# A change to a kernel

A Trainium2 kernel in raw Bass for eight cores. Each change is traced through the code before it is run; then its result is given, and at the end why.

## The inputs

From the reference program:

~~~python
D_MODEL = 2048
BATCH = 4
SEQ = 4096
DEPTH = 1
MIX_WIDTH = D_MODEL
HEAD_DIM = 128
ATTN_WIDTH = MIX_WIDTH // 2
ATTN_HEADS = ATTN_WIDTH // HEAD_DIM
POOL_WIDTH = MIX_WIDTH - ATTN_WIDTH
POOL_WINDOWS = (2, 4, 8, 16)
POOL_GROUPS = len(POOL_WINDOWS)
POOL_GROUP_WIDTH = POOL_WIDTH // POOL_GROUPS
IN_WIDTH = 3 * ATTN_WIDTH + POOL_WIDTH
MOBA_BLOCK = 256
MOBA_TOPK = 3
Q_CHUNK = 64
REL_BUCKETS = 32
REL_MAX_DIST = 1024
D_FF = 256 * ((8 * D_MODEL // 3 + 255) // 256)
CONV_WIDTH = 3
EPS = 1e-6
NEG = -1e30
def setup_inputs(seed: int = 0) -> dict:
    key = jax.random.key(seed)
    ks = jax.random.split(key, 16)
    f32 = jnp.float32
    nrm = lambda k, shape, s: jax.random.normal(k, shape, f32) * s
    return {
        'x': nrm(ks[0], (BATCH, SEQ, D_MODEL), 1.0),
        'attn_norm_g': 1.0 + nrm(ks[1], (DEPTH, D_MODEL), 0.02),
        'w_in': nrm(ks[2], (DEPTH, D_MODEL, IN_WIDTH), D_MODEL ** -0.5),
        'q_norm_g': 1.0 + nrm(ks[3], (DEPTH, HEAD_DIM), 0.02),
        'k_norm_g': 1.0 + nrm(ks[4], (DEPTH, HEAD_DIM), 0.02),
        'rel_bias': nrm(ks[5], (ATTN_HEADS, REL_BUCKETS), 0.5),
        'pool_w': nrm(ks[6], (DEPTH, POOL_GROUPS, POOL_GROUP_WIDTH, POOL_GROUP_WIDTH), POOL_GROUP_WIDTH ** -0.5),
        'pool_scale': 1.0 + nrm(ks[7], (DEPTH, POOL_WIDTH), 0.1),
        'w_out': nrm(ks[8], (DEPTH, MIX_WIDTH, D_MODEL), MIX_WIDTH ** -0.5),
        'ffn_norm_g': 1.0 + nrm(ks[9], (DEPTH, D_MODEL), 0.02),
        'w_up': nrm(ks[10], (DEPTH, D_MODEL, 2 * D_FF), D_MODEL ** -0.5),
        'conv_w': nrm(ks[11], (DEPTH, CONV_WIDTH, 2 * D_FF), CONV_WIDTH ** -0.5),
        'conv_b': nrm(ks[12], (DEPTH, 2 * D_FF), 0.01),
        'w_down': nrm(ks[13], (DEPTH, D_FF, D_MODEL), D_FF ** -0.5),
    }
~~~

## The kernel

This version passes the check below. Parts that the changes do not touch are left out, as marked.

~~~python
import math
import numpy as np
import concourse.bass as bass
import concourse.mybir as mybir
from contextlib import ExitStack
from concourse.bass_utils import run_bass_kernel_spmd
F32 = mybir.dt.float32
BF16 = mybir.dt.bfloat16
AF = mybir.ActivationFunctionType
ALU = mybir.AluOpType
AX = mybir.AxisListType
D = 2048
S = 4096
HD = 128
NH = 8
DFF = 5632
NJ = DFF // 128
EPS = 1e-6
BIG = 32768.0
NWIN = 4
HALO = 17
HW = HALO + 512
SEG = 514
NQT = 17
QTW = NQT * 128
NQ = 4 * 512 + 8
NSEG = 2
GW = 512
GU = NSEG * SEG
CH = 343
GC = 3 * CH
RC = (2, 516)
STRIP = 1920
NKH = 28
def WS(s):
    return 512 + 1024 * s
def build_program():
    nc = bass.Bass("TRN2", target_bir_lowering=False)
    pe, act, dve, pool, sp = nc.tensor, nc.scalar, nc.vector, nc.gpsimd, nc.sync
    def din(name, shape, dt=F32):
        return nc.dram_tensor(name, list(shape), dt, kind="ExternalInput").ap()
# ... lines 42 to 56 left out
    strip_d = din("strip", [NH, 128, STRIP])
# ... lines 58 to 63 left out
    out_d = nc.dram_tensor("out", [16, 128, 2048], F32, kind="ExternalOutput").ap()
    kT_s = nc.dram_tensor("kT_s", [NH, 128, S], BF16, kind="Internal").ap()
    qT_s = nc.dram_tensor("qT_s", [NH, 128, NQ], BF16, kind="Internal").ap()
    v_s = nc.dram_tensor("v_s", [NH, 128, 32, 128], BF16, kind="Internal").ap()
    strip_s = nc.dram_tensor("strip_s", [NH, 128, STRIP], BF16, kind="Internal").ap()
    mk_s = nc.dram_tensor("mk_s", [NH, 4, 16, 512], BF16, kind="Internal").ap()
    mkh_s = nc.dram_tensor("mkh_s", [NH, 16, 8], BF16, kind="Internal").ap()
    mT_s = nc.dram_tensor("mT_s", [6, 128, 8, CH], BF16, kind="Internal").ap()
    x1_s = nc.dram_tensor("x1_s", [24, 128, 4, CH], F32, kind="Internal").ap()
    hn2_s = nc.dram_tensor("hn2_s", [12, 128, 4, CH], BF16, kind="Internal").ap()
    top = ExitStack()
    uid = [0]
    def sb(name, shape, dt, stack=top):
        uid[0] += 1
        return stack.enter_context(nc.sbuf_tensor("sb%d_%s" % (uid[0], name), list(shape), dt))
    def sem(name, stack=top):
        return stack.enter_context(nc.semaphore(name))
    pp = [top.enter_context(nc.psum_tensor("pp%d" % i, [128, 1024], F32)) for i in range(4)]
    ppb = [p.bitcast(BF16) for p in pp]
    ps = [pp[b // 2][:, 512 * (b % 2):512 * (b % 2) + 512] for b in range(8)]
    ps7b = ppb[3][:, 1024:2048]
    ones_b = sb("ones_b", [128, 128], BF16)
# ... lines 86 to 97 left out
    nb31 = sb("nb31", [128, 8], F32)
    base = (nc.sbuf_base + 31) // 32 * 32
    def at(name, shape, dt, off):
        return nc.alloc_sbuf_tensor_at(name, list(shape), dt, offset=base + off)
# ... lines 102 to 119 left out
    def load_constants():
        sp.dma_start(out=gqk[:], in_=gqk_d).then_inc(d_cs, 16)
        sp.dma_start(out=pscale[:], in_=pscale_d).then_inc(d_cs, 16)
        sp.dma_start(out=bias31[:], in_=bias31_d).then_inc(d_cs, 16)
        sp.dma_start(out=flag[:], in_=flag_d).then_inc(d_cs, 16)
        sp.dma_start(out=g2T[:], in_=g2T_d).then_inc(d_cs, 16)
        sp.dma_start(out=cw[:], in_=cw_d).then_inc(d_cs, 16)
        sp.dma_start(out=cb[:], in_=cb_d).then_inc(d_cs, 16)
    dve.memset(ones_b[:], 1.0).then_inc(s_one, 1)
    dve.memset(epsc[:], EPS).then_inc(s_one, 1)
    dve.memset(zcol[:], 0.0).then_inc(s_one, 1)
    s_stage = sem("s_stage")
    nstage = [0]
    def stage_end():
        nstage[0] += 1
        for e in (pe, act, dve, pool, sp):
            e.drain().then_inc(s_stage, 1)
        for e in (pe, act, dve, pool, sp):
            e.wait_ge(s_stage, 5 * nstage[0])
    def stage1():
        hnO = at("hnO", [128, 16, NWIN * HW], BF16, 0)
        W = [at("W%d" % i, [128, 4, 16, 128], BF16, 67712 + 16384 * i) for i in range(4)]
# ... lines 142 to 148 left out
        sqx = [at("sqx%d" % i, [128, 4, 256], BF16, 199808 + 2048 * i) for i in range(2)]
# ... lines 150 to 168 left out
        poolw_b = at("poolw_b", [128, 4, 2, 256], BF16, 178048)
        d_x = [sem("d_x%d" % i) for i in range(8)]
        d_w = [sem("d_w%d" % i) for i in range(16)]
        d_stg = [sem("d_stg%d" % i) for i in range(3)]
        d_vst = [sem("d_vst%d" % i) for i in range(2)]
        d_mst = [sem("d_mst%d" % i) for i in range(2)]
        raw = at("raw", [128, 480], F32, 206720)
        sx = at("sx", [128, 480], BF16, 208640)
        d_bl, d_bs = sem("d_bl"), sem("d_bs")
        s_bs = sem("s_bs")
        d_late, d_pw = sem("d_late"), sem("d_pw")
        s_sx = sem("s_sx")
        s_ss = sem("s_ss")
        s_rx = sem("s_rx")
        s_hn = sem("s_hn")
        s_cp = sem("s_cp")
        s_mm = sem("s_mm")
        s_evd = sem("s_evd")
        s_eva = sem("s_eva")
# ... lines 188 to 205 left out
        extra = {}
        def after(U, st):
            extra.setdefault(U, []).append(st)
        def plan_norm(c, t_sq, t_rs, t_hn):
            for a in range(2):
                i = 2 * c + a
                for p in range(4):
                    after(t_sq[a][p], ("sq", i, p))
                    after(t_sq[a][p] + 1, ("ss", i, p))
                after(t_rs[a], ("rs", i))
                for p in range(4):
                    after(t_hn[a][p], ("hn", i, p))
                if i + 2 < 16:
                    after(t_hn[a][3], ("x", i + 2))
            if c % 2 == 0:
                after(t_hn[1][3], ("cp", c // 2))
        plan_norm(1, ((2, 2, 3, 3), (4, 4, 5, 5)), (4, 6), ((4, 4, 5, 5), (6, 6, 7, 7)))
        plan_norm(2, (range(18, 22), range(22, 26)), (22, 26), ((24, 24, 25, 25), (27, 28, 29, 30)))
        for c in range(3, 8):
            B = 32 + 16 * (c - 3)
            plan_norm(c, (range(B + 1, B + 5), range(B + 5, B + 9)), (B + 5, B + 9),
                      (range(B + 6, B + 10), range(B + 10, B + 14)))
        steps += [("x", 0), ("x", 1), ("w", 0)]
        for a in range(2):
            for p in range(4):
                steps += [("sq", a, p), ("ss", a, p)]
            steps.append(("rs", a))
            steps += [("hn", a, p) for p in range(4)] + [("x", 2 + a)]
        steps += [("w", 1), ("cp", 0), ("w", 2), ("w", 3)]
        for j in range(32):
            after(16 + 3 * j, ("bl", j))
            after(18 + 3 * j, ("bs", j))
        u = 0
        last_u = {}
        pend = None
        def flush():
            if pend is not None:
                steps.append(pend)
# ... lines 244 to 315 left out
        NA = n_a
        n_d = 0
        dve_at = {}
        for st in steps:
# ... lines 320 to 322 left out
        def unit_read(e, v):
            if ev[v][0] == "d":
                e.wait_ge(s_evd, dve_at[v])
            else:
                e.wait_ge(s_eva, ev[v][1])
        def hn_of(c):
            return hnX[:, :, :] if c % 2 == 0 else hnO[:, :, HW * (c // 2) + HALO:HW * (c // 2) + HW]
        def prog_sp():
            for st in steps:
# ... lines 332 to 354 left out
                        sp.dma_start(out=v_s[4 * si:4 * si + 4, :, 4 * c:4 * c + 4, :].rearrange("h p t d -> p h (t d)"),
                                     in_=vst[vn % 2][:].rearrange("p h t d -> p h (t d)")).then_inc(d_vst[vn % 2], 16)
                elif st[0] == "bl":
                    j = st[1]
                    if j:
                        sp.wait_ge(s_bs, j)
                    sp.dma_start(out=raw[:], in_=strip_d[j // 4, :, 480 * (j % 4):480 * (j % 4) + 480]).then_inc(d_bl, 16)
                elif st[0] == "bs":
                    j = st[1]
                    sp.wait_ge(s_bs, j + 1)
                    sp.dma_start(out=strip_s[j // 4, :, 480 * (j % 4):480 * (j % 4) + 480], in_=sx[:]).then_inc(d_bs, 16)
                elif st[0] == "late":
                    sp.wait_ge(s_mm, last_u[6, 3] + 1)
                    sp.wait_ge(s_cp, 4)
                    sp.dma_start(out=gmask[:], in_=gmask_d).then_inc(d_late, 16)
                    sp.dma_start(out=own[:], in_=own_d).then_inc(d_late, 16)
                    sp.dma_start(out=corr[:], in_=corr_d).then_inc(d_late, 16)
# ... lines 372 to 378 left out
                elif st[0] == "ready":
# ... lines 380 to 384 left out
                        sp.wait_ge(d_mst[i], 192)
                        sp.wait_ge(d_vst[i], 128)
                    sp.wait_ge(d_qs[0], 16)
                    sp.dma_start(out=kTh[0][:], in_=kT_s[0]).then_inc(d_k[0], 16)
                    sp.dma_start(out=vh[0][:, :, 0:128], in_=v_s[0]).then_inc(d_v[0], 16)
                    sp.dma_start(out=qTh[0][:], in_=qT_s[0]).then_inc(d_q[0], 16)
                    sp.wait_ge(d_bs, 512)
                    sp.dma_start(out=strip[0][:], in_=strip_s[0]).then_inc(d_st[0], 16)
                elif st[0] == "mask":
                    h = st[1]
                    sp.wait_ge(s_mc, h + 1)
                    sp.dma_start(out=mk_s[h].rearrange("(a s) n q -> (s n q) a", a=2).rearrange("(p q) a -> p a q", q=128),
                                 in_=mkT[h % 2][:]).then_inc(d_mk[h % 2], 16)
                    sp.dma_start(out=mkh_s[h], in_=mkh[h % 2][0:16, :]).then_inc(d_mk[h % 2], 16)
        def prog_pool():
            pool.dma_start(out=ident_b[:], in_=ident_d).then_inc(d_cp, 16)
            for st in steps:
                if st[0] == "w":
                    x = st[1]
                    if x == 0:
                        pool.wait_ge(d_x[7], 16)
                    elif x == 2:
                        pool.wait_ge(d_x[7], 32)
                    elif x >= 4:
                        pool.wait_ge(s_mm, last_u[7, x - 4] + 1)
                    for a in range(4):
                        src = w_v[x - 2, :, 4 * a:4 * a + 4, :] if x in (2, 3) else w_kpq[x if x < 2 else x - 2, :, a, :, :]
                        dst = Wv[x - 2][:, 4 * a:4 * a + 4, :] if x in (2, 3) else W[x % 4][:, a, :, :]
                        pool.dma_start(out=dst, in_=src).then_inc(d_w[4 * (x % 4) + a], 16)
                elif st[0] == "cp":
                    s = st[1]
                    pool.wait_ge(s_hn, 8 * (2 * s + 1))
                    pool.tensor_copy(out=hnO[:, :, HW * s:HW * s + HALO], in_=hnX[:, :, 512 - HALO:512]).then_inc(s_cp, 1)
                elif st[0] == "late":
                    pool.wait_ge(s_hn, 64)
                    pool.dma_start(out=poolw_b[:], in_=pool_w.rearrange("g (kh p) c -> p g kh c", p=128)).then_inc(d_pw, 16)
        def prog_pe():
            pe.wait_ge(s_one, 3)
            for st in steps:
                if st[0] == "ss":
                    _, i, p = st
                    pe.wait_ge(s_sx, 4 * i + p + 1)
                    if p == 0 and i >= 2:
                        pe.wait_ge(s_rx, 2 * (i - 2) + 1)
                    for b in range(4):
                        ins = pe.matmul(ps[6][:, 256 * (i % 2):256 * (i % 2) + 256], ones_b[:], sqx[p % 2][:, b, :],
                                        start=(p == 0 and b == 0), stop=(p == 3 and b == 3))
                    ins.then_inc(s_ss, 1)
                elif st[0] in ("k", "v", "p", "q"):
                    u = st[1]
                    if u >= 4:
                        unit_read(pe, u - 4)
                    bank = u % 4
# ... lines 438 to 487 left out
                elif st[0] == "qk":
# ... lines 489 to 491 left out
                    if kq >= 2:
                        pe.wait_ge(s_rd, kq - 1)
                    pe.matmul(ps[4 + kq % 2][:, 0:w], ones_b[:], sqb[kq % 2][:, 0:w], start=True, stop=True).then_inc(s_rot, 1)
                elif st[0] == "gate":
                    h = st[1]
# ... lines 497 to 514 left out
        for st in steps:
            if st[0] == "qk" and st[4] == 12:
                q_done[st[3]] = dve_at[st[1]]
        def prog_act():
            act.wait_ge(s_one, 3)
            for st in steps:
                if st[0] == "sq":
# ... lines 522 to 524 left out
                    if k >= 2:
                        act.wait_ge(s_ss, k - 1)
                    act.activation(out=sqx[p % 2][:], in_=xr[i % 2][:, 4 * p:4 * p + 4, :], func=AF.Square).then_inc(s_sx, 1)
                elif st[0] == "rs":
                    i = st[1]
# ... lines 530 to 532 left out
                    act.activation(out=xrs[i % 2][:], in_=ps[6][:, 256 * (i % 2):256 * (i % 2) + 256], func=AF.Ln,
                                   bias=epsc[:], scale=1.0 / D).then_inc(s_rx, 1)
                    act.wait_ge(s_rx, 2 * i + 1)
                    act.activation(out=xrs[i % 2][:], in_=xrs[i % 2][:], func=AF.Exp, bias=zcol[:], scale=-0.5
                                   ).then_inc(s_rx, 1)
                elif st[0] in ("k", "q"):
                    u, kq = st[1:3]
                    w = 8 if st[0] == "q" and st[4] == 4 else 512
                    act.wait_ge(s_mm, u + 1)
                    if kq >= 2:
                        act.wait_ge(s_rot, kq - 1)
                    act.activation(out=sqb[kq % 2][:, 0:w], in_=ps[u % 4][:, 0:w], func=AF.Square).then_inc(s_sq, 1)
                elif st[0] == "qk":
                    _, u, kq, h, c, _ = st
# ... lines 547 to 550 left out
                    act.activation(out=rr[kq % 2][:, 0:w], in_=ps[4 + kq % 2][:, 0:w], func=AF.Ln, bias=epsc[:],
                                   scale=1.0 / HD).then_inc(s_rd, 1)
                    act.wait_ge(s_rd, kq + 1)
                    act.activation(out=rr[kq % 2][:, 0:w], in_=rr[kq % 2][:, 0:w], func=AF.Exp, bias=zcol[:],
                                   scale=-0.5).then_inc(s_rr, 1)
                elif st[0] == "p":
                    _, u, t, n, na = st
# ... lines 558 to 561 left out
                    if n < 2:
                        act.activation(out=pT[t % 2][:, n, HALO:HW], in_=ps[u % 4][:], func=AF.Copy).then_inc(s_eva, 1)
                    else:
                        act.activation(out=pT[t % 2][:, :, 0:HALO],
                                       in_=ps[u % 4][:, 0:2 * HALO].rearrange("p (s c) -> p s c", s=2),
                                       func=AF.Copy).then_inc(s_eva, 1)
                elif st[0] == "po":
                    _, u, gi, n, na = st
# ... lines 570 to 574 left out
                    act.activation(out=mst[k % 2][:, half, :], in_=ps[u % 4][:, 0:CH], func=AF.Identity, bias=zcol[:],
                                   scale=pscale[:, 2 * g + half:2 * g + half + 1]).then_inc(s_eva, 1)
                elif st[0] == "mask":
                    h = st[1]
# ... lines 579 to 581 left out
                    act.activation(out=mkT[h % 2][:].rearrange("p a q -> p (a q)"), in_=ps7b[:, 544:800], func=AF.Copy)
                    act.activation(out=mkh[h % 2][0:16, :], in_=ps7b[0:16, 800:808], func=AF.Copy).then_inc(s_mc, 1)
                elif st[0] == "bs":
                    j = st[1]
                    act.wait_ge(d_bl, 16 * (j + 1))
                    if j == 0:
                        act.wait_ge(s_gqs, 2)
                    else:
                        act.wait_ge(d_bs, 16 * j)
                    act.activation(out=sx[:], in_=raw[:], func=AF.Exp, bias=nb31[:, j // 4:j // 4 + 1], scale=1.0
                                   ).then_inc(s_bs, 1)
        u_of_kq = {kq: u for u, kq in kq_of_u.items()}
        def prog_dve():
            def scales():
                dve.wait_ge(d_cs, 112)
                dve.tensor_scalar(out=gqs[:], in0=gqk[:, 0:1], scalar1=float(HD ** -0.5), scalar2=None,
                                  op0=ALU.mult).then_inc(s_gqs, 1)
                dve.tensor_scalar(out=nb31[:], in0=bias31[:], scalar1=-1.0, scalar2=None, op0=ALU.mult).then_inc(s_gqs, 1)
                dve.wait_ge(s_gqs, 2)
            dve.wait_ge(d_g1, 16)
            n_pd = 0
            for st in steps:
                if st[0] == "hn":
                    _, i, p = st
                    c, t0 = i // 2, 256 * (i % 2)
                    dve.wait_ge(s_rx, 2 * i + 2)
                    if c % 2 == 0 and c and i % 2 == 0 and p == 0:
                        dve.wait_ge(s_mm, last_u[c - 2, 3] + 1)
# ... lines 610 to 617 left out
                elif st[0] == "qk":
# ... lines 619 to 622 left out
                    if c < 8:
# ... lines 624 to 629 left out
                        dve.tensor_reduce(out=kmf[:, h, 2 * c:2 * c + 2], in_=stg[kq % 3][:].rearrange("p (n k) -> p n k", n=2),
                                          axis=AX.X, op=ALU.add).then_inc(s_km, 1)
                    else:
                        n = c - 8
# ... lines 634 to 712 left out
        for st in steps:
# ... lines 714 to 720 left out
    def stage2():
# ... lines 722 to 731 left out
        PT = [at("PT%d" % i, [128, 1024], BF16, 199808 + 2048 * i) for i in range(4)]
# ... lines 733 to 765 left out
        NP = len(pairs)
        first_pair[NH] = NP
        def width(m):
            _, s, n, tiles, _ = pairs[m]
            return tiles[1][1] + 512 - tiles[1][2]
# ... lines 771 to 776 left out
        ring = []
        def use(kind, k):
            ring.append((kind, k))
            return len(ring) - 1
        r_of = {}
        def scores_ahead(m):
            while len(r_of) < min(m + 4, NP):
                if len(ring) >= 3:
                    kind, k = ring[-3]
                    ready = {"ex": k, "hx": first_pair[min(k, NH - 1)] + 30, "hc": first_pair[min(k, NH - 1)] + 35, "tc": last_of.get(k, 0) + 4}[kind]
                    if ready > m:
                        return
                j = len(r_of)
                r_of[j] = use("ex", j)
                steps.append(("sc", j, r_of[j]))
# ... lines 792 to 824 left out
        for st in steps:
# ... lines 826 to 832 left out
        for st in steps:
# ... lines 834 to 839 left out
        def ring_free(r):
            if r < 3:
                return
            kind, k = ring[r - 3]
            if kind == "ex":
                pe.wait_ge(s_ex, ex_at[k])
            elif kind == "hx":
                pe.wait_ge(s_ex, hx_at[k])
            elif kind == "tc":
                pe.wait_ge(s_tc, k + 1)
            else:
                pe.wait_ge(s_hc, 2 * k + 2)
        def col(s):
            return GC * (s // 2) + SEG * (s % 2)
        def load_rows(h, s):
            n = 4 * s + 3
            sp.wait_ge(d_mk[h % 2], 32 * (h // 2 + 1))
            sp.dma_start(out=mrow[s][:].rearrange("p n q -> p (n q)"),
                         in_=mk_s[h, s, 0:n, :].rearrange("n q -> (n q)").unsqueeze(0).to_broadcast([128, 512 * n])
                         ).then_inc(d_mr[s], 16)
        def halves(t):
            return t[:].rearrange("p (a q) -> p a q", a=2)
        def near_bias(h, x0):
            a = strip[h % 2][:, x0:x0 + 512]
            return bass.AP(a.tensor, a.offset, [a.ap[0], [128, 2], [1, 512]])
# ... lines 865 to 904 left out
        def prog_pool():
            for st in steps:
                if st[0] == "wo" and st[1] < 16:
                    cc = st[1]
                    pool.wait_ge(s_pv, st[2])
                    pool.dma_start(out=wo_sb[:, cc, :], in_=w_out_v[:, cc, :]).then_inc(d_wo, 16)
        def prog_pe():
            pe.wait_ge(s_vz, 6)
            for st in steps:
                if st[0] == "sc":
                    _, m, r = st
                    h, s, n, tiles, near = pairs[m]
                    i = h % 2
                    if m == first_pair[h]:
                        pe.wait_ge(d_k[i], 16 * (h // 2 + 1))
                        pe.wait_ge(d_q[i], 16 * (h // 2 + 1))
                    ring_free(r)
                    for kt, o, q0 in tiles:
                        ins = pe.matmul(pp[r % 3][:, o:o + 512 - q0], kTh[i][:, 128 * kt:128 * kt + 128],
                                        qTh[i][:, 512 * s + q0:512 * s + 512], start=True, stop=True)
                    ins.then_inc(s_sc, 1)
                elif st[0] == "un":
                    m = st[1]
                    h, s, n, tiles, near = pairs[m]
                    i, f = h % 2, 4 * h + s
                    if m == first_pair[h]:
                        pe.wait_ge(d_v[i], 16 * (h // 2 + 1))
                    pe.wait_ge(s_dv, dv_end[m])
                    for a, (kt, o, q0) in enumerate(tiles):
                        for t in range(q0 // 128, 4):
                            first = m in slot_first and a == 0 and t % 2 == 0
                            if first and f:
                                pe.wait_ge(s_nr, 3 * f - 1 + t // 2)
                            last = a == 1 and (t == 1 and m in bank6_end or t == 3 and m in slot_end)
                            ins = pe.matmul(acc[:, t // 2, t % 2, :], PT[m % 4][:, o + 128 * t - q0:o + 128 * t - q0 + 128],
                                            vh[i][:, kt, 0:129], start=first, stop=last)
                    ins.then_inc(s_pv, 1)
                elif st[0] == "tp":
                    _, f, r = st
                    pe.wait_ge(s_nr, 3 * f + 3)
                    ring_free(r)
                    for t in range(4):
                        ins = pe.transpose(ppb[r % 3][:, 128 * t:128 * t + 128], on[f % 2][:, t, :], ident_b[:])
                    ins.then_inc(s_tp, 1)
                elif st[0] == "hq":
                    _, h, r = st
                    i = h % 2
                    ring_free(r)
                    for kt in range(NKH):
                        ins = pe.matmul(pp[r % 3][:, 8 * kt:8 * kt + 8], kTh[i][:, 128 * kt:128 * kt + 128],
                                        qTh[i][:, 2048:2056], start=True, stop=True)
                    ins.then_inc(s_sc, 1)
                elif st[0] == "hv":
                    _, h, r = st
                    i = h % 2
                    ring_free(r)
                    pe.wait_ge(s_hd, 5 * h + 5)
                    for kt in range(NKH):
                        pe.matmul(pp[r % 3][:, 0:8], vh[i][:, kt, 0:128], PTh[i][:, 8 * kt:8 * kt + 8],
                                  start=(kt == 0), stop=(kt == NKH - 1))
                    pe.matmul(pp[r % 3][:, 512:520], ones_b[:], hsb[:], start=True, stop=True).then_inc(s_hv, 1)
# ... lines 966 to 993 left out
        def prog_dve():
# ... lines 995 to 1000 left out
            for st in steps:
                if st[0] == "un":
                    m = st[1]
                    h, s, n, tiles, near = pairs[m]
                    P = PT[m % 4]
# ... lines 1006 to 1050 left out
                elif st[0] == "hx":
                    h = st[1]
                    i = h % 2
                    P = PTh[i]
# ... lines 1055 to 1086 left out
    def tail():
        gT = at("gT", [128, NJ, 1024], BF16, 0)
        sg = [at("sg%d" % i, [128, NSEG, GW], F32, 90112 + 4096 * i) for i in range(2)]
        H = at("H", [128, 16, GC], BF16, 109952)
# ... lines 1091 to 1093 left out
        cur = [o]
        def ring(name, n, shape, dt):
            size = up32(int(np.prod(shape[1:])) * (4 if dt is F32 else 2))
            tiles = [at("%s%d" % (name, i), shape, dt, cur[0] + size * i) for i in range(n)]
            cur[0] += size * n
            return tiles
# ... lines 1100 to 1104 left out
        rt = ring("rt", 4, [128, GC], F32)
        x1_v = x1_s.rearrange("(g n q) p b c -> g n q p b c", g=2, n=3)
        cur[0] = o
        x1r = ring("x1r", 5, [128, 4, CH], F32)
        xt = ring("xt", 3, [128, 2, CH], F32)
        spl = ring("spl", 2, [128, 4, CH], BF16)
        sq = ring("sq", 3, [128, CH], BF16)
        rs2 = ring("rs2", 2, [128, CH], F32)
        ln2 = ring("ln2", 1, [128, CH], F32)[0]
        d_xt = [sem("d_xt%d" % i) for i in range(3)]
        d_x1 = [sem("d_x1%d" % i) for i in range(5)]
        d_sp = [sem("d_sp%d" % i) for i in range(2)]
        s_om = sem("s_om")
        s_x1 = sem("s_x1")
        s_sq2 = sem("s_sq2")
        s_st2 = sem("s_st2")
        s_rs = sem("s_rs")
        s_h2 = sem("s_h2")
        s_fl = sem("s_fl")
        d_H = sem("d_H")
        d_wu = [sem("d_wu%d" % i) for i in range(2)]
        d_wd = [sem("d_wd%d" % i) for i in range(2)]
# ... lines 1127 to 1135 left out
        NU3 = 96
# ... lines 1137 to 1140 left out
        def load_wu(x):
            if x >= 2:
                pool.wait_ge(s_um, 6 * (x - 1))
            pool.dma_start(out=wub[x % 2][:], in_=w_up[x % NJ]).then_inc(d_wu[x % 2], 16)
        def load_wd(y):
            if y >= 2:
                pool.wait_ge(s_dm, 2 * (y - 1))
            pool.dma_start(out=wdb[y % 2][:], in_=w_down[y % 16]).then_inc(d_wd[y % 2], 16)
        def prog_pool():
            load_wu(0)
            load_wu(1)
            for u in range(NU3):
                if u % 4 == 3:
                    k = u // 4
                    pool.wait_ge(s_x1, u + 1)
                    pool.dma_start(out=x1_s[k], in_=x1r[k % 5][:]).then_inc(d_x1[k % 5], 16)
                for nn, q in norm_at.get(u, []):
                    if nn >= 3:
                        k = 4 * (nn - 3) + q
                        pool.wait_ge(s_h2, 16 * nn + 4 * q + 4)
                        pool.dma_start(out=hn2_s[k], in_=spl[k % 2][:]).then_inc(d_sp[k % 2], 16)
            for Gf in range(2):
                for j in range(NJ):
# ... lines 1164 to 1175 left out
        def prog_sp():
            def load_mT(n):
                sp.wait_ge(s_om, 16 * (n - 1))
                sp.dma_start(out=mTb[n % 2][:], in_=mT_s[n]).then_inc(d_mT[n % 2], 16)
            def load_xt(p):
                if p >= 3:
                    sp.wait_ge(s_x1, 2 * (p - 2))
                sp.dma_start(out=xt[p % 3][:], in_=xto[p]).then_inc(d_xt[p % 3], 16)
# ... lines 1184 to 1195 left out
            for Gf in range(2):
                def load_rt(v):
                    g, m = v // 16, v % 16
                    if v >= 4:
                        sp.wait_ge(d_o[v % 4], 16 * (v // 4))
                    sp.dma_start(out=rt[v % 4][:].rearrange("p (n c) -> p n c", n=3),
                                 in_=x1_v[g, :, m // 4, :, m % 4, :].rearrange("n p c -> p n c")
                                 ).then_inc(d_rt[v % 4], 16)
                if Gf == 0:
                    sp.wait_ge(s_um, 6 * NJ)
                    for k in range(12):
                        n, q = k // 4, k % 4
                        sp.dma_start(out=H[:, 4 * q:4 * q + 4, CH * n:CH * n + CH], in_=hn2_s[k]).then_inc(d_H, 16)
                sp.wait_ge(s_cv, 5 * NJ * (Gf + 1))
                for v in range(16 * Gf, 16 * Gf + 3):
# ... lines 1211 to 1214 left out
                    sp.wait_ge(s_da, 2 * v + 2)
                    sp.dma_start(out=out_d[v % 16, :, 1024 * Gf:1024 * Gf + 1024].rearrange("p (s t) -> p s t", s=NSEG),
                                 in_=win(rt[v % 4], 2)).then_inc(d_o[v % 4], 16)
            for i in range(4):
                sp.wait_ge(d_o[i], 128)
        def prog_pe():
            def sums(u):
                pe.wait_ge(s_sq2, u + 1)
                if u % 16 == 0 and u >= 32:
                    pe.wait_ge(s_rs, 2 * (u // 16 - 2) + 1)
                pe.matmul(ps[6 + (u // 16) % 2][:, 0:CH], ones_b[:], sq[u % 3][:], start=(u % 16 == 0),
                          stop=(u % 16 == 15)).then_inc(s_st2, 1)
            pe.wait_ge(d_wo, 256)
            for u in range(NU3):
                n, do = u // 16, u % 16
                a0 = CH * n
                if do == 0:
                    pe.wait_ge(d_mT[n % 2], 16 * (n // 2 + 1))
                if u >= 6:
                    pe.wait_ge(s_x1, u - 5)
                for cc in range(16):
                    src = aT[:, cc, a0:a0 + CH] if cc < 8 else mTb[n % 2][:, cc - 8, :]
                    ins = pe.matmul(ps[u % 6][:, 0:CH], wo_sb[:, cc, do * 128:(do + 1) * 128], src,
                                    start=(cc == 0), stop=(cc == 15))
                ins.then_inc(s_om, 1)
                if u >= 2:
                    sums(u - 2)
            sums(NU3 - 2)
            sums(NU3 - 1)
            pe.wait_ge(s_fl, 1)
            pe.wait_ge(s_x1, NU3)
            pe.wait_ge(s_rs, 12)
            for Gf in range(2):
                if Gf:
                    pe.wait_ge(d_H, 192)
                for j in range(NJ):
                    x = NJ * Gf + j
                    pe.wait_ge(d_wu[x % 2], 16 * (x // 2 + 1))
                    for b in range(6):
                        gv, c = b // 3, b % 3
                        if x >= 1:
                            pe.wait_ge(s_y0, 6 * (x - 1) + b + 1)
                        for dc in range(16):
                            ins = pe.matmul(ps[b][:, 0:CH], wub[x % 2][:, gv, dc, :], H[:, dc, CH * c:CH * c + CH],
                                            start=(dc == 0), stop=(dc == 15))
                        ins.then_inc(s_um, 1)
                for v in range(32 * Gf, 32 * Gf + 32):
                    y, c = v // 2, v % 2
                    pe.wait_ge(d_wd[y % 2], 16 * (y // 2 + 1))
                    if v >= 2:
                        pe.wait_ge(s_da, v - 1)
                    for j in range(NJ):
                        if v == 32 * Gf and j >= 38:
                            pe.wait_ge(s_cv, 5 * (NJ * Gf + j + 1))
                        elif v == 32 * Gf and j == 0:
                            pe.wait_ge(s_cv, 5 * (NJ * Gf + 38))
                        ins = pe.matmul(ps[6 + v % 2][:], wdb[y % 2][:, j, :], gT[:, j, 512 * c:512 * c + 512],
                                        start=(j == 0), stop=(j == NJ - 1))
                    ins.then_inc(s_dm, 1)
        def prog_act():
            for u in range(NU3):
                n = u // 16
                act.wait_ge(s_x1, u + 1)
                if u >= 3:
                    act.wait_ge(s_st2, u - 2)
                act.activation(out=sq[u % 3][:], in_=x1r[(u // 4) % 5][:, u % 4, :], func=AF.Square).then_inc(s_sq2, 1)
                if u % 16 == 3 and n or u == NU3 - 1:
                    for nn in ([n - 1] if u % 16 == 3 else [n]):
                        act.wait_ge(s_st2, 16 * nn + 16)
                        act.activation(out=ln2[:], in_=ps[6 + nn % 2][:, 0:CH], func=AF.Ln, bias=epsc[:],
                                       scale=1.0 / D).then_inc(s_rs, 1)
                        act.wait_ge(s_rs, 2 * nn + 1)
                        if nn >= 2:
                            act.wait_ge(s_h2, 16 * (nn - 1))
                        act.activation(out=rs2[nn % 2][:], in_=ln2[:], func=AF.Exp, bias=zcol[:],
                                       scale=-0.5).then_inc(s_rs, 1)
            act.wait_ge(s_h2, 96)
            for i in range(2):
# ... lines 1293 to 1295 left out
            for x in range(2 * NJ):
                j, i = x % NJ, x % 2
                for b in range(6):
# ... lines 1299 to 1305 left out
                    act.activation(out=yb[i][gv][:, CH * c:CH * c + CH], in_=ps[b][:, 0:CH], func=AF.Identity,
                                   bias=cb[:, jj:jj + 1], scale=cw[:, 2, jj:jj + 1]).then_inc(s_y0, 1)
                act.wait_ge(s_cv, 5 * x + 2)
                if x == NJ or x == NJ + 1:
                    for k in range(4):
                        act.wait_ge(d_o[k], 64)
                act.activation(out=sg[i][:], in_=win(yb[i][0], 2), func=AF.Silu).then_inc(s_sg, 1)
        def win(t, first):
            return t[:, 0:GU].rearrange("p (s c) -> p s c", s=NSEG)[:, :, first:first + GW]
        def prog_dve():
            for u in range(NU3):
                n, do, k = u // 16, u % 16, u // 4
                dve.wait_ge(d_xt[(u // 2) % 3], 16 * (u // 6 + 1))
                dve.wait_ge(s_om, u + 1)
                if k >= 5:
                    dve.wait_ge(d_x1[k % 5], 16 * (k // 5))
                    dve.wait_ge(s_h2, 4 * (k - 4))
                dve.tensor_tensor(out=x1r[k % 5][:, u % 4, :], in0=ps[u % 6][:, 0:CH], in1=xt[(u // 2) % 3][:, u % 2, :],
                                  op=ALU.add).then_inc(s_x1, 1)
                for nn, q in norm_at.get(u, []):
                    dve.wait_ge(s_rs, 2 * nn + 2)
                    if nn >= 3 and 4 * (nn - 3) + q >= 2:
                        kk = 4 * (nn - 3) + q
                        dve.wait_ge(d_sp[kk % 2], 16 * (kk // 2))
                    for b in range(4):
                        d = 4 * q + b
                        if nn < 3:
                            dst = H[:, d, CH * nn:CH * nn + CH]
                        else:
                            dst = spl[(4 * (nn - 3) + q) % 2][:, b, :]
                        dve.scalar_tensor_tensor(out=dst, in0=x1r[(4 * nn + q) % 5][:, b, :], scalar=g2T[:, d:d + 1],
                                                 in1=rs2[nn % 2][:], op0=ALU.mult, op1=ALU.mult).then_inc(s_h2, 1)
                    if (nn, q) == (2, 3):
                        dve.wait_ge(s_h2, 48)
                        dve.tensor_scalar(out=H[:, :, 0:2], in0=H[:, :, 0:2], scalar1=flag[:], scalar2=None,
                                          op0=ALU.mult).then_inc(s_fl, 1)
            for Gf in range(2):
                for j in range(NJ):
                    x = NJ * Gf + j
                    i = x % 2
                    for gv in range(2):
                        jj = NJ * gv + j
                        u, y = ub[i][gv], yb[i][gv]
                        dve.wait_ge(s_y0, 6 * x + 3 * gv + 3)
                        dve.scalar_tensor_tensor(out=win(y, 2), in0=win(u, 1), scalar=cw[:, 1, jj:jj + 1], in1=win(y, 2),
                                                 op0=ALU.mult, op1=ALU.add).then_inc(s_cv, 1)
                        dve.wait_ge(s_cv, 5 * x + 2 * gv + 1)
                        dve.scalar_tensor_tensor(out=win(y, 2), in0=win(u, 0), scalar=cw[:, 0, jj:jj + 1], in1=win(y, 2),
                                                 op0=ALU.mult, op1=ALU.add).then_inc(s_cv, 1)
                    dve.wait_ge(s_sg, x + 1)
                    dve.wait_ge(s_cv, 5 * x + 4)
                    dve.tensor_tensor(out=gT[:, j, :].rearrange("p (s t) -> p s t", s=NSEG), in0=sg[i][:],
                                      in1=win(yb[i][1], 2), op=ALU.mult).then_inc(s_cv, 1)
                for v in range(32 * Gf, 32 * Gf + 32):
                    y, c0 = v // 2, RC[v % 2]
                    dve.wait_ge(d_rt[y % 4], 16 * (y // 4 + 1))
                    dve.wait_ge(s_dm, v + 1)
                    dve.tensor_tensor(out=rt[y % 4][:, c0:c0 + 512], in0=ps[6 + v % 2][:], in1=rt[y % 4][:, c0:c0 + 512],
                                      op=ALU.add).then_inc(s_da, 1)
        prog_pool()
        prog_sp()
# ... lines 1367 to 1376 left out
def _rel_bucket_np(n):
    n = np.maximum(n, 0)
    max_exact = 16
    nf = np.maximum(n, max_exact).astype(np.float32)
    large = max_exact + (np.log(nf / np.float32(max_exact)) / np.float32(math.log(1024 / max_exact))
                         * np.float32(32 - max_exact)).astype(np.int32)
    large = np.minimum(large, 31)
    return np.where(n < max_exact, n, large)
# ... lines 1385 to 1403 left out
    def stat(c0):
        return w_in[:, c0:c0 + 512].reshape(16, 128, 4, 128).transpose(1, 2, 0, 3)
    def mov(c0):
        return w_in[:, c0:c0 + 512].reshape(16, 128, 512).transpose(1, 0, 2)
# ... lines 1408 to 1427 left out
    for core in range(8):
# ... lines 1429 to 1448 left out
def unpack_core(o, full, core):
    b, r = core // 2, core % 2
    got = np.asarray(o).reshape(D, 4, 512).transpose(1, 2, 0)
    want = full[b].reshape(4, 2, 512, D)[:, r]
    return got, want
_NC_CACHE = {}
def kernel(**inputs):
    maps = _prep_inputs(inputs)
    if "nc" not in _NC_CACHE:
        _NC_CACHE["nc"] = build_program()
    nc = _NC_CACHE["nc"]
    res = run_bass_kernel_spmd(nc, maps, core_ids=list(range(8)))
    out = np.empty((4, S, D), np.float32)
    for core in range(8):
        got, want = unpack_core(res.results[core]["out"], out, core)
        want[:] = got
    return out
~~~

## The check

Each version is built for the chip and then run in the instruction-level simulator with its race detector on. The run must end, and the outputs must be finite and agree with the reference within bounds. A version can fail by a data race, a semaphore race, a deadlock, NaN or inf, wrong values, a read of memory that it has not written, or a refusal by the build. The simulator fills memory that was never written with NaN and refuses most reads of bytes that still belong to an earlier tile.

## Change 1, to the kernel above

~~~diff
--- before.py
+++ after.py
@@ -172,12 +172,14 @@
         d_stg = [sem("d_stg%d" % i) for i in range(3)]
         d_vst = [sem("d_vst%d" % i) for i in range(2)]
         d_mst = [sem("d_mst%d" % i) for i in range(2)]
-        raw = at("raw", [128, 480], F32, 206720)
-        sx = at("sx", [128, 480], BF16, 208640)
+        raw = at("raw", [128, 384], F32, 206720)
+        sx = at("sx", [128, 384], BF16, 208256)
+        sqf = at("sqf", [128, 256], F32, 209024)
         d_bl, d_bs = sem("d_bl"), sem("d_bs")
         s_bs = sem("s_bs")
         d_late, d_pw = sem("d_late"), sem("d_pw")
         s_sx = sem("s_sx")
+        s_sp = sem("s_sp")
         s_ss = sem("s_ss")
         s_rx = sem("s_rx")
         s_hn = sem("s_hn")
@@ -211,7 +213,11 @@
                 i = 2 * c + a
                 for p in range(4):
                     after(t_sq[a][p], ("sq", i, p))
-                    after(t_sq[a][p] + 1, ("ss", i, p))
+                    if i < 4:
+                        after(t_sq[a][p] + 1, ("ss", i, p))
+                    else:
+                        after(t_sq[a][p], ("sp", i, p))
+                        after(t_sq[a][p] + 2, ("ss", i, p))
                 after(t_rs[a], ("rs", i))
                 for p in range(4):
                     after(t_hn[a][p], ("hn", i, p))
@@ -220,11 +226,11 @@
             if c % 2 == 0:
                 after(t_hn[1][3], ("cp", c // 2))
         plan_norm(1, ((2, 2, 3, 3), (4, 4, 5, 5)), (4, 6), ((4, 4, 5, 5), (6, 6, 7, 7)))
-        plan_norm(2, (range(18, 22), range(22, 26)), (22, 26), ((24, 24, 25, 25), (27, 28, 29, 30)))
+        plan_norm(2, (range(18, 22), range(22, 26)), (23, 27), ((24, 25, 26, 26), (28, 28, 29, 30)))
         for c in range(3, 8):
             B = 32 + 16 * (c - 3)
-            plan_norm(c, (range(B + 1, B + 5), range(B + 5, B + 9)), (B + 5, B + 9),
-                      (range(B + 6, B + 10), range(B + 10, B + 14)))
+            plan_norm(c, (range(B + 1, B + 5), range(B + 5, B + 9)), (B + 6, B + 10),
+                      (range(B + 7, B + 11), range(B + 11, B + 15)))
         steps += [("x", 0), ("x", 1), ("w", 0)]
         for a in range(2):
             for p in range(4):
@@ -232,9 +238,9 @@
             steps.append(("rs", a))
             steps += [("hn", a, p) for p in range(4)] + [("x", 2 + a)]
         steps += [("w", 1), ("cp", 0), ("w", 2), ("w", 3)]
-        for j in range(32):
-            after(16 + 3 * j, ("bl", j))
-            after(18 + 3 * j, ("bs", j))
+        for j in range(40):
+            after(8 + 3 * j, ("bl", j))
+            after(10 + 3 * j, ("bs", j))
         u = 0
         last_u = {}
         pend = None
@@ -358,11 +364,11 @@
                     j = st[1]
                     if j:
                         sp.wait_ge(s_bs, j)
-                    sp.dma_start(out=raw[:], in_=strip_d[j // 4, :, 480 * (j % 4):480 * (j % 4) + 480]).then_inc(d_bl, 16)
+                    sp.dma_start(out=raw[:], in_=strip_d[j // 5, :, 384 * (j % 5):384 * (j % 5) + 384]).then_inc(d_bl, 16)
                 elif st[0] == "bs":
                     j = st[1]
                     sp.wait_ge(s_bs, j + 1)
-                    sp.dma_start(out=strip_s[j // 4, :, 480 * (j % 4):480 * (j % 4) + 480], in_=sx[:]).then_inc(d_bs, 16)
+                    sp.dma_start(out=strip_s[j // 5, :, 384 * (j % 5):384 * (j % 5) + 384], in_=sx[:]).then_inc(d_bs, 16)
                 elif st[0] == "late":
                     sp.wait_ge(s_mm, last_u[6, 3] + 1)
                     sp.wait_ge(s_cp, 4)
@@ -388,7 +394,7 @@
                     sp.dma_start(out=kTh[0][:], in_=kT_s[0]).then_inc(d_k[0], 16)
                     sp.dma_start(out=vh[0][:, :, 0:128], in_=v_s[0]).then_inc(d_v[0], 16)
                     sp.dma_start(out=qTh[0][:], in_=qT_s[0]).then_inc(d_q[0], 16)
-                    sp.wait_ge(d_bs, 512)
+                    sp.wait_ge(d_bs, 640)
                     sp.dma_start(out=strip[0][:], in_=strip_s[0]).then_inc(d_st[0], 16)
                 elif st[0] == "mask":
                     h = st[1]
@@ -415,6 +421,17 @@
                     s = st[1]
                     pool.wait_ge(s_hn, 8 * (2 * s + 1))
                     pool.tensor_copy(out=hnO[:, :, HW * s:HW * s + HALO], in_=hnX[:, :, 512 - HALO:512]).then_inc(s_cp, 1)
+                elif st[0] == "sp":
+                    _, i, p = st
+                    k = 4 * (i - 4) + p
+                    pool.wait_ge(s_sx, 4 * i + p + 1)
+                    if k:
+                        pool.wait_ge(s_sp, 3 * k)
+                    pool.tensor_tensor(out=sqf[:], in0=sqx[p % 2][:, 0, :], in1=sqx[p % 2][:, 1, :], op=ALU.add).then_inc(s_sp, 1)
+                    pool.wait_ge(s_sp, 3 * k + 1)
+                    pool.tensor_tensor(out=sqf[:], in0=sqf[:], in1=sqx[p % 2][:, 2, :], op=ALU.add).then_inc(s_sp, 1)
+                    pool.wait_ge(s_sp, 3 * k + 2)
+                    pool.tensor_tensor(out=sqx[p % 2][:, 0, :], in0=sqf[:], in1=sqx[p % 2][:, 3, :], op=ALU.add).then_inc(s_sp, 1)
                 elif st[0] == "late":
                     pool.wait_ge(s_hn, 64)
                     pool.dma_start(out=poolw_b[:], in_=pool_w.rearrange("g (kh p) c -> p g kh c", p=128)).then_inc(d_pw, 16)
@@ -423,12 +440,16 @@
             for st in steps:
                 if st[0] == "ss":
                     _, i, p = st
-                    pe.wait_ge(s_sx, 4 * i + p + 1)
-                    if p == 0 and i >= 2:
-                        pe.wait_ge(s_rx, 2 * (i - 2) + 1)
-                    for b in range(4):
+                    if i < 4:
+                        pe.wait_ge(s_sx, 4 * i + p + 1)
+                    else:
+                        pe.wait_ge(s_sp, 3 * (4 * (i - 4) + p) + 3)
+                    if p == 0 and i:
+                        pe.wait_ge(s_rx, 2 * (i - 1) + 1)
+                    nb = 4 if i < 4 else 1
+                    for b in range(nb):
                         ins = pe.matmul(ps[6][:, 256 * (i % 2):256 * (i % 2) + 256], ones_b[:], sqx[p % 2][:, b, :],
-                                        start=(p == 0 and b == 0), stop=(p == 3 and b == 3))
+                                        start=(p == 0 and b == 0), stop=(p == 3 and b == nb - 1))
                     ins.then_inc(s_ss, 1)
                 elif st[0] in ("k", "v", "p", "q"):
                     u = st[1]
@@ -588,7 +609,7 @@
                         act.wait_ge(s_gqs, 2)
                     else:
                         act.wait_ge(d_bs, 16 * j)
-                    act.activation(out=sx[:], in_=raw[:], func=AF.Exp, bias=nb31[:, j // 4:j // 4 + 1], scale=1.0
+                    act.activation(out=sx[:], in_=raw[:], func=AF.Exp, bias=nb31[:, j // 5:j // 5 + 1], scale=1.0
                                    ).then_inc(s_bs, 1)
         u_of_kq = {kq: u for u, kq in kq_of_u.items()}
         def prog_dve():
@@ -1108,7 +1129,8 @@
         x1r = ring("x1r", 5, [128, 4, CH], F32)
         xt = ring("xt", 3, [128, 2, CH], F32)
         spl = ring("spl", 2, [128, 4, CH], BF16)
-        sq = ring("sq", 3, [128, CH], BF16)
+        sq = ring("sq", 6, [128, CH], BF16)
+        sqf2 = ring("sqf2", 1, [128, CH], F32)[0]
         rs2 = ring("rs2", 2, [128, CH], F32)
         ln2 = ring("ln2", 1, [128, CH], F32)[0]
         d_xt = [sem("d_xt%d" % i) for i in range(3)]
@@ -1117,6 +1139,7 @@
         s_om = sem("s_om")
         s_x1 = sem("s_x1")
         s_sq2 = sem("s_sq2")
+        s_sf = sem("s_sf")
         s_st2 = sem("s_st2")
         s_rs = sem("s_rs")
         s_h2 = sem("s_h2")
@@ -1150,6 +1173,14 @@
             load_wu(0)
             load_wu(1)
             for u in range(NU3):
+                if u < NU3 - 4 and u % 4:
+                    f = 3 * (u // 4) + u % 4 - 1
+                    pool.wait_ge(s_sq2, u + 1)
+                    if f:
+                        pool.wait_ge(s_sf, f)
+                    pool.tensor_tensor(out=sq[u % 6][:] if u % 4 == 3 else sqf2[:],
+                                       in0=sq[(u - 1) % 6][:] if u % 4 == 1 else sqf2[:], in1=sq[u % 6][:],
+                                       op=ALU.add).then_inc(s_sf, 1)
                 if u % 4 == 3:
                     k = u // 4
                     pool.wait_ge(s_x1, u + 1)
@@ -1218,12 +1249,16 @@
             for i in range(4):
                 sp.wait_ge(d_o[i], 128)
         def prog_pe():
-            def sums(u):
-                pe.wait_ge(s_sq2, u + 1)
-                if u % 16 == 0 and u >= 32:
-                    pe.wait_ge(s_rs, 2 * (u // 16 - 2) + 1)
-                pe.matmul(ps[6 + (u // 16) % 2][:, 0:CH], ones_b[:], sq[u % 3][:], start=(u % 16 == 0),
-                          stop=(u % 16 == 15)).then_inc(s_st2, 1)
+            def sums(u, k):
+                n = k // 4
+                if k == 23:
+                    pe.wait_ge(s_sq2, u + 1)
+                else:
+                    pe.wait_ge(s_sf, 3 * k + 3)
+                if k % 4 == 0 and n >= 2:
+                    pe.wait_ge(s_rs, 2 * (n - 2) + 1)
+                pe.matmul(ps[6 + n % 2][:, 0:CH], ones_b[:], sq[u % 6][:], start=(k % 4 == 0),
+                          stop=(k % 4 == 3 if k < 23 else u == NU3 - 1)).then_inc(s_st2, 1)
             pe.wait_ge(d_wo, 256)
             for u in range(NU3):
                 n, do = u // 16, u % 16
@@ -1237,10 +1272,11 @@
                     ins = pe.matmul(ps[u % 6][:, 0:CH], wo_sb[:, cc, do * 128:(do + 1) * 128], src,
                                     start=(cc == 0), stop=(cc == 15))
                 ins.then_inc(s_om, 1)
-                if u >= 2:
-                    sums(u - 2)
-            sums(NU3 - 2)
-            sums(NU3 - 1)
+                if u >= 6 and u % 4 == 2:
+                    sums(u - 3, (u - 6) // 4)
+                if u == NU3 - 1:
+                    for v in range(NU3 - 4, NU3):
+                        sums(v, 23)
             pe.wait_ge(s_fl, 1)
             pe.wait_ge(s_x1, NU3)
             pe.wait_ge(s_rs, 12)
@@ -1275,12 +1311,15 @@
             for u in range(NU3):
                 n = u // 16
                 act.wait_ge(s_x1, u + 1)
-                if u >= 3:
-                    act.wait_ge(s_st2, u - 2)
-                act.activation(out=sq[u % 3][:], in_=x1r[(u // 4) % 5][:, u % 4, :], func=AF.Square).then_inc(s_sq2, 1)
+                if u >= 6:
+                    if (u - 6) % 4 < 3:
+                        act.wait_ge(s_sf, 3 * ((u - 6) // 4) + max((u - 6) % 4, 1))
+                    else:
+                        act.wait_ge(s_st2, (u - 6) // 4 + 1)
+                act.activation(out=sq[u % 6][:], in_=x1r[(u // 4) % 5][:, u % 4, :], func=AF.Square).then_inc(s_sq2, 1)
                 if u % 16 == 3 and n or u == NU3 - 1:
                     for nn in ([n - 1] if u % 16 == 3 else [n]):
-                        act.wait_ge(s_st2, 16 * nn + 16)
+                        act.wait_ge(s_st2, 4 * nn + 4 if nn < 5 else 27)
                         act.activation(out=ln2[:], in_=ps[6 + nn % 2][:, 0:CH], func=AF.Ln, bias=epsc[:],
                                        scale=1.0 / D).then_inc(s_rs, 1)
                         act.wait_ge(s_rs, 2 * nn + 1)
~~~

### Trace

1. Hunks in order.
 - Stage 1 buffers: `raw` and `sx` shrink to 384 columns, `sqf` [128,256] F32 appears at 209024, and semaphore `s_sp` is added.
 - `plan_norm`: for i>=4 there is a new step `sp`, and `ss` moves from t+1 to t+2. The `rs`/`hn` slots move one later.
 - Strip pieces: 32 of 480 become 40 of 384, starting at unit 8; the `d_bs` target is 640; the indices use `j // 5`.
 - Pool: three adds per `sp` step.
 - PE `ss`: a new wait, one matmul for i>=4, and the bank-6 wait moves from i-2 to i-1.
 - Tail: `sq` ring 3 to 6, new `sqf2`, new `s_sf`, Pool adds in groups of four, PE `sums(u, k)`, and new ACT waits.

2. Stage 1 addresses. `sqx` ends at 199808+4096 = 203904. `raw` is 206720+1536 = 208256, where `sx` starts; `sx` is 768 bytes, to 209024; `sqf` is 1024, to 210048. The three do not overlap. The old end was 209600, so 448 bytes are added. `base` depends on constants in left-out lines, so the total against the limit cannot be formed. Constants of the visible shapes (`ones_b`, `ident_b`, `cw`, `cb` and small columns) would come to about 2.3 KB, against about 212,800 less 210048, about 2,750.

3. Strip pieces. 5*384 = 1920 = STRIP, and j=39 gives head 7, columns 1536 to 1920. `bl` j is at unit 8+3j and waits `s_bs` j, raised by `bs` j-1 at 7+3j, which is earlier. ACT `bs` j waits `d_bl` 16(j+1) and `d_bs` 16j, so `sx` is rewritten only after its DMA has landed. SP issues at most one piece per semaphore at a time. The end is 40*16 = 640, matching `sp.wait_ge(d_bs, 640)`. The last `bs` is at 127, within the first 128 units.

4. Can `bs` 0 at unit 10 (18 before) hang on `act.wait_ge(s_gqs, 2)`? The call of `scales()` is in a left-out line (partly left out: prog_dve). The k-norm needs `gqk`, which the same `d_cs` covers, from the first units. The printed lines show no dependence of `scales` on `bs`, so nothing printed makes a cycle.

5. Pool `sp`, i=4, p=0: k=0, waits `s_sx` 17, writes `sqf` (`s_sp` 1), waits 1, adds (2), waits 2, writes `sqx[0][:,0,:]` (3). PE waits `3*(0)+3` = 3. For i=15, p=3: k=47, the wait is 141, ending at 144, and PE waits 144. The `sqf` rewrite waits `s_sp` 3k, after the third add that read it. The overwritten column 0 was read by the first add, already waited for. Operands are all SBUF, which suits GpSimd; the Trainium skill says consecutive Pool instructions need a semaphore when another core's partitions are read, and here partitions stay put and waits exist anyway.

6. Is `sqx` rewritten too soon? ACT step number k waits `s_ss` k-1, i.e. the `ss` two steps back. That `ss` waits the three Pool adds, so Pool's reads and its write are ordered transitively before ACT's write.

7. Order of the moved steps. For c=3, B=32: `sq` at 33..36, `ss` at 35..38, `rs` at 38; second half `sq` 37..40, `ss` 39..42, `rs` 42; `hn` 39..42 and 43..46. `sq(6,2)` at 35 waits for `ss(6,0)` at 35, appended two trips before it. `ss(6,3)` at 38 is appended before `rs(6)`, because `after(t_rs[a], ...)` follows the p loop. For c=2: `ss` 20..23, `rs` 23; then `ss` 24..27, `rs` 27. `hn` ends at 30 for c=2 and at B+14 otherwise, before chunk c starts if the first pass has 16 units per chunk, as the slot constants suggest. Every printed wait points backwards in `steps`.

8. Bank 6. Both halves of `ps[6]` share a bank and its zero region. `ss(i,0)` now waits `2*(i-1)+1`, i.e. Ln of i-1. i=1 waits 1, from `rs` 0 earlier in `steps`. i=3 at unit 5 waits 5, from `rs(2)` at unit 4. i=5 at 24 waits 9, from `rs(4)` at 23. i=6 at 35 waits 11, from `rs(5)` at 27. This is stricter than before: `start` no longer clears while the other half is unread. One matmul per `ss` with start at p=0 and stop at p=3 makes one group of four; `s_ss` still rises once per step.

9. Pool neighbours. The `w` steps with x>=4 wait on `last_u[7, ...]` and `late` waits `s_hn` 64; their places in `steps` are left out (partly left out: prog_pool sees the same list). The last `sp` is at 104, and a step needing chunk 7's matmuls belongs after it by its own wait. `cp` of c=2 is at 30, and the next `sp` at 33.

10. Tail Pool adds. u=1: f=0, sqf2 = sq0+sq1, `s_sf` 1. u=2: waits 1, then 2. u=3: waits 2, writes `sq[3]`, 3. u=5: f=3, waits 3 before rewriting `sqf2`. Last, u=91: f=68, ends at 69. Units 92 to 95 are skipped.

11. PE `sums`. u=6: `sums(3,0)` waits `s_sf` 3. u=50: `sums(47,11)` waits 36, stops group 2. u=94: `sums(91,22)` waits 69. u=95: units 92..95 with k=23 wait `s_sq2` 93..96, none starts, and only 95 stops. `s_st2` total: 23+4 = 27. ACT waits 4nn+4 (4, 8, 12, 16, 20), then 27. Group 5 begins at k=20 with start. The bank reuse wait is `2*(n-2)+1`, as before.

12. Slot reuse in the ring of six. u=6 (slot 0, unit 0) waits `s_sf` 1, the add that read it. u=7 waits 1, u=8 waits 2. u=9 rewrites unit 3's slot and waits `s_st2` 1, the PE read. u=50: u-6=44, k=11, waits 34. u=95: u-6=89, waits 3*22+1 = 67. Each is the last reader of that slot.

13. Is there a cycle? ACT at 4k+9 needs `sums` issued at PE unit 4k+6, but `s_x1` 4k+10 already requires PE past that. PE at 4k+6 needs Pool unit 4k+3, needing ACT 4k+3. ACT's `rs` at u=16n+3 follows its own `sq` and needs k=4n-1, issued at PE unit 16n+2; `s_x1` 16n+4 means PE reached 16n+3. Pool's new waits come ahead of the `x1_s` and `hn2_s` DMAs of the same u, and need only ACT's `sq` of u, which needs DVE's add of u, ahead of DVE's norms for u. No cycle.

14. Tail space. `sq` grows 3*704 = 2112 and `sqf2` takes 1376: +3488, ring total 51008 above `o`. `o` is left out (lines 1091-1093), so the sum cannot be formed. If `o` followed `H` (142880) plus two 8192-byte `wub`, it would be 159264, ending at 210272, near the stage-1 end and under about 212,800 with about 2.3 KB of constants. The later overlay of `sq` by conv buffers is ordered by ACT's `s_h2` 96, which lies behind `s_rs`, `s_st2` and `s_sf`.

15. Numbers. A sum of four squares is rounded once to bf16 before a fp32 sum over 128 partitions; relative error near 2^-9 averages out. All values are non-negative and finite.

16. Weighing. No fault is found. The riskiest new access is Pool's in-place write of `sqx[p % 2][:, 0, :]`, closed by `pe.wait_ge(s_sp, 3 * (4 * (i - 4) + p) + 3)` and ACT's `s_ss` wait. What remains is the unseen space total and the unseen placement of `scales` and late Pool steps. The forecast is a pass.

Verdict before the run: it passes the check (chance of passing: 84 in 100).

### Result

The version passed the check. It also gave the right result on a Trainium2 chip.

## Why change 1 passed

A near version failed with a data race:

~~~text
PsumBankConflict: PSUM bank conflict (core 0): Activation READ(pp3) and the earlier PE WRITE(pp3) both use PSUM bank 6, partitions 0-31, and nothing orders them: the earlier instruction is PE instruction #485 and engine Activation is only synchronized with PE instructions through #468.
Prior Instruction I-1646 :  PE Matmult out=[dt.float32@pp3_set+256:[[1024, 128], [1, 256]]] in=[dt.bfloat16@sqx0_78_set:[[1024, 128], [1, 256]], dt.bfloat16@sb1_ones_b_set:[[128, 128], [1, 128]]] start_tensor_calc=True stop_tensor_calc=False tile_size=(128, 128) tile_position=(0, 0)  update:S[s_ss]++1
[cut]
~~~

From that version to this one:

~~~diff
--- before.py
+++ after.py
@@ -445,6 +445,6 @@
                     else:
                         pe.wait_ge(s_sp, 3 * (4 * (i - 4) + p) + 3)
-                    if p == 0 and i >= 2:
-                        pe.wait_ge(s_rx, 2 * (i - 2) + 1)
+                    if p == 0 and i:
+                        pe.wait_ge(s_rx, 2 * (i - 1) + 1)
                     nb = 4 if i < 4 else 1
                     for b in range(nb):
~~~

The easiest place to break is PSUM bank 6, which holds both 256-column halves of `ps[6]`. The change moves `rs(4)` from unit 22 to 23, while `sq(5,0)` stays at 22. On the in-order ACT queue that square now runs ahead of the Ln that reads half 0. So neither `s_sx` nor the `s_sp` count built on it tells PE that this Ln has finished when `ss(5,0)` writes half 1 at unit 24. The line that keeps it right is `pe.wait_ge(s_rx, 2 * (i - 1) + 1)`: for i=5 it waits for 9, the increment of Ln 4.

The near version waited on `2 * (i - 2) + 1`, that is 7, which Ln 3 already gives. Its message shows a PE write at `pp3_set+256` with start True and stop False: an odd i, p=0, one matmul. Its `update:S[s_ss]++1` on a first matmul needs i of at least 4, so it is `ss(i,0)` for an odd i from 5 on. In the printed code only the Ln of `rs` reads bank 6 on ACT in this stage, so the read is the Ln of i-1. The message does not say which i; `ss(5,0)` against Ln 4 is the first such pair. Odd i from 7 on have the same order (`sq` at B+5, `rs` at B+6).

Before the change, `rs(4)` stood ahead of `sq(5,0)` in the list, so `s_sx` covered the Ln.

The message and the Trainium skill's PSUM page give the same rule: two engines may not touch one bank and quadrant unordered, whatever the columns. The near version on a chip: not run.

The trace in hindsight. The forecast was right. Step 8 decided it: it recounted the new wait correctly (i=5 waits 9, from `rs(4)`), but reasoned from `start` clearing, not from ACT reading a bank that PE writes.

Step 8 says "`start` no longer clears while the other half is unread", and its "no longer" is false. In the kernel before the change that never happened: `rs(4)` preceded `sq(5,0)`, both at unit 22, and `ss(5,0)` waited on its `s_sx`. Step 7 listed the new slots without noting that order flip.

Step 1 is false where it says that the `rs`/`hn` slots move one later: for c=2 four of the eight `hn` slots (24, 28, 29 and 30) stay, and only the other four move. The other numbers hold on recount. Steps 2, 4, 9 and 14 rested on left-out lines, and step 7 on a guess of 16 units per chunk; the pass settles that space fits and that nothing deadlocks.

To carry over. When steps are moved later on one engine, recheck each cross-engine wait that was covered only by that engine's queue order. For two halves of one PSUM bank, make the writer wait for the latest read of the other half, not only of its own.
